# A change to a kernel

A Trainium2 kernel in raw Bass. Each change is traced through the code before it is run; then its result is given, and at the end why.

## The inputs

From the reference program:

~~~python
D_MODEL = 2048
BATCH = 1
SEQ = 256
DEPTH = 2
MIX_WIDTH = 2048
CONV_WIDTH = 1024
CONV_KERNEL = 31
MOBA_HEADS = 8
MOBA_HEAD_DIM = 128
MOBA_WIDTH = MOBA_HEADS * MOBA_HEAD_DIM
MOBA_BLOCK = 256
MOBA_TOPK = 3
MOBA_QCHUNK = 32
EVEN_IN = 3 * CONV_WIDTH + 4 * MOBA_WIDTH
DSA_HEADS = 16
DSA_HEAD_DIM = 128
DSA_WIDTH = DSA_HEADS * DSA_HEAD_DIM
Q_LORA = 512
KV_LORA = 256
IDX_HEADS = 16
IDX_DIM = 64
DSA_TOPK_MAX = 256
DSA_QCHUNK = 128
ODD_IN = Q_LORA + KV_LORA + IDX_DIM + IDX_HEADS + DSA_WIDTH
N_EVEN = (DEPTH + 1) // 2
N_ODD = DEPTH // 2
EPS = 1e-6
CHUNK = 64
N_MIXERS = 3
DA_HEAD_DIM = 128
DA_HEADS = D_MODEL // (2 * DA_HEAD_DIM)
DA_VALUE_DIM = 2 * DA_HEAD_DIM
Q_BLOCK = 128
S5_GROUP = 16
S5_GROUPS = D_MODEL // S5_GROUP
S5_STATE = 64
S5_DT_MIN = 0.001
S5_DT_MAX = 0.1
RET_QK_DIM = 256
RET_HEADS = D_MODEL // RET_QK_DIM
RET_V_DIM = 2 * RET_QK_DIM
ROPE_BASE = 10000.0
D_FF = 4 * D_MODEL
N_A = (DEPTH + N_MIXERS - 1) // N_MIXERS
N_C = DEPTH // N_MIXERS
def setup_inputs(seed=0):
    out = dict(first_inputs(seed))
    for name, value in second_inputs(seed + 1).items():
        if name != "x":
            out[name + "_2"] = value
    return out
def setup_inputs(seed=0):
    import zlib
    import numpy as np
    out = dict(_drawn_inputs(seed))
    spreads = {}
    factors = {'even_norm': 6.215,
     'even_b_glu': 7.424,
     'even_b_dw': 4.061,
     'even_conv_ln_g': 6.694,
     'even_conv_ln_b': 7.648,
     'even_b_pw': 4.753,
     'odd_norm': 3.673,
     'odd_q_norm': 5.036,
     'odd_kv_norm': 8.0,
     'odd_ik_ln_g': 5.045,
     'odd_ik_ln_b': 5.931,
     'norm_mlp_2': 2.677,
     'norm_final_2': 7.773,
     'a_subln_2': 3.842,
     'b_a_re_2': 64.0,
     'b_a_im_2': 35.128,
     'b_log_dt_2': 40.256,
     'b_b_re_2': 49.576,
     'b_b_im_2': 49.48,
     'b_c_re_2': 50.024,
     'b_c_im_2': 48.88}
    for name, (base, spread) in spreads.items():
        noise = np.random.default_rng([zlib.crc32(name.encode()), seed]).standard_normal(out[name].shape)
        drawn = base * np.exp(spread * noise) if base else spread * noise
        out[name] = jnp.asarray(drawn.astype(out[name].dtype))
    for name, factor in factors.items():
        out[name] = (out[name] * factor).astype(out[name].dtype)
    return out
~~~

## The kernel

This version passes the check below. Parts that the changes do not touch are left out, as marked.

~~~python
from contextlib import ExitStack
import itertools
import math
import numpy as np
import concourse.bass as bass
from concourse import mybir
ALU = mybir.AluOpType
ACT = mybir.ActivationFunctionType
AX = mybir.AxisListType
F32 = mybir.dt.float32
F32R = mybir.dt.float32r
I32 = mybir.dt.int32
# ... lines 13 to 34 left out
    def up(self, key, by=1):
        self.n += by
        self.at[key] = self.n
        return self.sem, by
# ... lines 39 to 46 left out
def build_program(nc, t):
    top = ExitStack()
    signals = []
    def sb(name, shape, dt=F32, ctx=top):
        return ctx.enter_context(nc.sbuf_tensor(name, shape, dt))
    def sig(name):
        signals.append(Signal(top.enter_context(nc.semaphore(f"s_{name}"))))
        return signals[-1]
# ... lines 55 to 60 left out
    WT = [sb("WT1", [128, 2, 4, 128], ctx=ctx)]
# ... lines 62 to 68 left out
    RD = [sb("RD2", [128, 2, 4, 160], ctx=ctx)]
# ... lines 70 to 74 left out
    A1h = sb("A1h", [128, 16, 256], F32R, ctx)
    A1l = sb("A1l", [128, 16, 256], F32R, ctx)
    ctx.close()
    HT = sb("HT", [128, 16, 256])
    US = sb("US", [128, 64, 64])
    CV = sb("CV", [128, 640])
    CID = sb("CID", [128, 256])
# ... lines 82 to 85 left out
    G = [top.enter_context(nc.psum_tensor(f"G{i}", [128, 512], F32)) for i in range(4)]
    TB = [top.enter_context(nc.psum_tensor(f"T{i}", [128, 512], F32)) for i in range(4)]
    PARITY = CV[:, NCOLS:NCOLS + 2]
    IDENT = CID[:, 0:128]
# ... lines 90 to 170 left out
    VAR5 = sb("VAR5", [128, 3072], ctx=ctxs)
    TCF, TSF = (t.rearrange("p a b -> p (a b)") for t in (TC[:, :, :], TS[:, :, :]))
    BR = [TCF[:, 1024 * i:1024 * i + 1024] for i in range(2)]
    T1, T2 = (TCF[:, 2048 + 512 * i:2560 + 512 * i].rearrange("p (a b) -> p a b", b=16) for i in range(2))
# ... lines 175 to 180 left out
    CDQ = [VAR5[:, 512 * i:512 * i + 512].rearrange("p (a b) -> p a b", b=128) for i in range(2)]
    CTM = [VAR5[:, 1024 + 512 * i:1536 + 512 * i].rearrange("p (a b) -> p a b", b=32) for i in range(2)]
    CTD = [VAR5[:, 2048 + 256 * i:2304 + 256 * i].rearrange("p (a b) -> p a b", b=16) for i in range(2)]
    MG, YG = ([VAR5[:, 512 * n + 256 * i:512 * n + 256 * i + 256] for i in range(2)] for n in (2, 3))
# ... lines 185 to 191 stand in the diff
    HPI = NS[:, 20:21]
    WT = [LAM[:, :, :, :].rearrange("p a b c -> p (a b c)").rearrange("p (a b c) -> p a b c", a=2, b=4)] + WT
# ... lines 194 to 200 stand in the diff
        RE = [sb(f"RE{i}{j}", [128, 512], ctx=ctx) for j in range(2)]
        SQ = [sb(f"SQ{i}{j}", [128, 512], ctx=ctx) for j in range(2)]
        B.append((sb(f"Bh{i}1", [128, 8, 256], F32R, ctx), sb(f"Bl{i}1", [128, 8, 256], F32R, ctx)))
# ... lines 204 to 208 left out
    WB = [sb(f"WB{i}", [128, 2, 4, 128], ctx=ctx) for i in range(2)]
    FD = [sb(f"FD{i}", [128, 4, 128], ctx=ctx) for i in range(2)]
    RD = [sb(f"RD{i}", [128, 2, 4, 160], ctx=ctx) for i in range(2)] + RD + [sb("RD3", [128, 2, 4, 160], ctx=ctx)]
    ZZ = [sb(f"ZZ{i}", [128, 2, 256], ctx=ctx) for i in range(2)]
    XX = [sb(f"XX{i}", [128, 2, 2, 256], ctx=ctx) for i in range(2)]
# ... lines 214 to 230 left out
    def weights(tag, w, K, n0, N=512, fm=False, first=0, steps=0, split=True):
# ... lines 232 to 234 left out
        bank = next(turn) if split else 2
        G_of[tag] = G[bank:bank + 2]
# ... lines 237 to 285 left out
    for i in range(4):
        weights(f"gl{i}", t["b_w_glu_2"][0], 2048, 512 * i, steps=1)
# ... lines 288 to 316 left out
    n_h = sig("n_h")
# ... lines 318 to 347 left out
    t_arg = sig("t_arg")
    t_tab = sig("t_tab")
    w_back = [sig(f"w_back{i}") for i in range(2)]
# ... lines 351 to 358 stand in the diff
    k_back = [sig(f"k_back{i}") for i in range(2)]
    mg = sig("mg")
    wt_t, wt_c = sig("wt_t"), sig("wt_c")
# ... lines 362 to 367 left out
    x_sum = sig("x_sum")
    fd_mm = sig("fd_mm")
    y_mm = sig("y_mm")
    gelu = sig("gelu")
    g_hi = sig("g_hi")
    g_low = sig("g_low")
# ... lines 374 to 381 stand in the diff
        return v.rearrange("p (k j) -> p j k", j=4)
    def block_bank(a):
        return G[a] if a < 2 else TB[2 + a % 2]
    def whole_bank(tag, i):
        return w_read[last_half(tag)] if i else bank0[tag]
    def x_ready(tag):
# ... lines 388 to 394 stand in the diff
    FIRST = [("turn", p) for p in range(2, 8)]
    STATS = [("turn", p) for p in range(4, 8)] + [("sq", 0), ("sq", 1), ("sq", 2), ("sq", 3), ("scale", 0), None, None,
                                                  ("rows", 0), ("gate", 0)]
# ... lines 398 to 417 left out
    def pe(e):
# ... lines 419 to 423 left out
        def beside(steps):
            side[0] = itertools.chain(side[0], steps)
# ... lines 426 to 428 left out
        def mm(out, lhsT, rhs, start, stop):
            return e.matmul(out, lhsT, rhs, start=start, stop=stop, skip_group_check=True)
        def gemm(tag, Ah, Al, ready=None, soon=None, at=2):
            kts, N, fm, order = SHAPE[tag]
            B, pair = G_of[tag], G.index(G_of[tag][0]) // 2
# ... lines 434 to 438 left out
            for h in range(kts // 2):
                n = next(half)
                e.wait_ge(*w_lo[n])
                for j in range(2):
                    kt = order[h // 2] + 2 * (h % 2) + j
                    if ready is not None:
                        ready(kt)
# ... lines 446 to 448 left out
                    if fm:
                        for s in range(4):
                            o = B[s // 2][:, 256 * (s % 2):256 * (s % 2) + 256]
                            ws = slice(128 * s, 128 * s + 128)
                            if fresh[0]:
                                fresh[0] = False
                                mm(o[:, 0:128], hi[:, ws], Ah[:, kt, 0:128], begin, False)
                                mm(o[:, 128:256], hi[:, ws], Ah[:, kt, 128:256], False, False)
                            else:
                                mm(o, hi[:, ws], Ah[:, kt, :], begin and s % 2 == 0, False)
                            mm(o, hi[:, ws], Al[:, kt, :], False, False)
                            m = mm(o, lo[:, ws], Ah[:, kt, :], False, end)
                            if end and s == 1:
                                m.then_inc(*bank0.up(tag))
                    else:
                        for i in range(2):
                            o = B[i][:, 0:N]
                            tk = slice(128 * i, 128 * i + 128)
                            mm(o, Ah[:, kt, tk], hi, begin, False)
                            mm(o, Ah[:, kt, tk], lo, False, False)
                            m = mm(o, Al[:, kt, tk], hi, False, end)
# ... lines 470 to 477 left out
        def gemm_by_tokens(tag, Ah, Al):
            N, B, pair = SHAPE[tag][1], G_of[tag], G.index(G_of[tag][0]) // 2
# ... lines 480 to 483 left out
            for i in range(2):
                o, tk = B[i][:, 0:N], slice(128 * i, 128 * i + 128)
                for kt in range(2 * RS):
                    n, j = ns[kt // 2], kt % 2
# ... lines 488 to 490 left out
                    mm(o, Ah[:, kt, tk], hi, kt == 0, False)
                    mm(o, Ah[:, kt, tk], lo, False, False)
                    m = mm(o, Al[:, kt, tk], hi, False, kt == 2 * RS - 1)
# ... lines 494 to 497 left out
        def norm_turn(ph, p):
            T = TB[2 + p % 2]
            if p >= 2:
                e.wait_ge(*(n_h if ph == "s" else n_l)[ph, p - 2])
# ... lines 502 to 517 left out
        def turn_p(T, p, key):
# ... lines 519 to 521 left out
            e.transpose(T[:, 256:384], p[:, 256:384], IDENT).then_inc(*p_t.up(key))
# ... lines 523 to 537 left out
        def a_ready(ph):
            def ready(kt):
                if kt % 2 == 0:
                    e.wait_ge(*n_l[ph, kt // 2])
# ... lines 542 to 551 left out
        def heads_e():
            for steps in HEADS_E:
                for what, h in steps:
# ... lines 555 to 565 left out
                    elif what == "mean":
                        e.wait_ge(*a_step["quads_y"])
                        mm(TB[1][:, 0:256], ONES, QS, True, True).then_inc(*t_mm.up(("ln", what)))
# ... lines 569 to 576 left out
                    elif what == "scores":
# ... lines 578 to 584 left out
                        mm(T[:, 128:384], QTe[:, h, 128:256], KTe[:, h, :], True, True).then_inc(*s_mm.up(("e", h)))
# ... lines 586 to 589 left out
                    elif what == "pv":
# ... lines 591 to 597 left out
                        mm(T[:, 128:256], Ve[:, 1, 128 * h:128 * h + 128], pT[:, 256:384], False, True).then_inc(
# ... lines 599 to 606 left out
        def pw_ready(kt):
            if kt % 2 == 0:
                e.wait_ge(*o_l["pw", kt // 2])
        def eo_ready(kt):
            if kt % 2 == 0:
                e.wait_ge(*(o_l["e", kt - 8 + 1] if kt >= 8 else o_l["ya", kt // 2]))
# ... lines 613 to 644 left out
        def q_ready(kt):
            if kt % 2 == 0:
                e.wait_ge(*o_l["cq", kt // 2])
# ... lines 648 to 652 left out
        def index_o():
            for h in range(16):
# ... lines 655 to 663 left out
                mm(T[:, 128:384], q[:, 128:256], k, True, True).then_inc(*s_mm.up(("ix", h)))
# ... lines 665 to 669 left out
        def round_o(heads):
            if "scores" in heads:
# ... lines 672 to 677 left out
                mm(T[:, 128:384], QTo[:, h, 128:256], k, True, True).then_inc(*s_mm.up(("o", h)))
# ... lines 679 to 691 left out
            if "keys" in heads:
# ... lines 693 to 698 left out
                mm(T[:, 0:256], w[:, 1, :], CKT[:, 1, :], False, True).then_inc(*k_mm.up(h))
# ... lines 700 to 704 left out
            if "pv" in heads:
# ... lines 706 to 712 left out
                mm(T[:, 128:256], V[:, 1, :], pT[:, 256:384], False, True).then_inc(*pv_mm.up(("o", h)))
# ... lines 714 to 742 left out
        for i in range(4):
            if i == 1:
                e.wait_ge(*k_c[15])
            gemm(f"oo{i}", A2ho, A2lo, None if i else (lambda kt: e.wait_ge(*o_l["o", kt])))
            beside(norm_block("a", i, f"oo{i}"))
        finish()
        def rescale():
            for what, k in (s or ("", 0) for s in RESCALE):
                if what == "exps":
                    e.wait_ge(*d_step["dots"])
                    mm(TB[2][:, 0:2], ONES, L[:, 0:2], True, True).then_inc(*t_mm.up("lam"))
# ... lines 754 to 758 left out
        def scores_a(i):
            Q, K = Qb[i % 2], Kb[i % 2]
            for h in (2 * i, 2 * i + 1):
                for u in range(2):
# ... lines 763 to 769 left out
                    mm(TB[u][:, 128:384], Q[:, c, 128:256], K[:, c, :], True, True).then_inc(*s_mm.up(("a", h, u)))
                    yield
        def outputs_a(i):
# ... lines 773 to 780 left out
            for h in hs:
# ... lines 782 to 788 left out
                mm(T[:, 0:256], pT[:, 0:128], v0, True, False)
                mm(T[:, 256:512], pT[:, 128:256], v0, False, False)
                mm(T[:, 256:512], pT[:, 256:384], v1, False, True).then_inc(*pv_mm.up(("a", h)))
                yield
            for h in hs:
                T = TB[h % 2]
                e.wait_ge(*o_d["a", h])
                for j in range(2):
                    for k in range(2):
                        m = e.transpose(T[:, 256 * j + 128 * k:256 * j + 128 * k + 128],
                                        OA[h % 2][:, k, 128 * j:128 * j + 128], IDENT)
# ... lines 800 to 803 left out
        for i in range(4):
            gemm(f"aq{i}", A1h, A1l, None if i else a_ready("a"))
            gemm(f"ak{i}", A1h, A1l)
            finish()
            beside(scores_a(i))
            gemm(f"av{i}", A1h, A1l)
            finish()
            beside(outputs_a(i))
        def ao_ready(kt):
            if kt % 2 == 0:
                e.wait_ge(*o_l["a", kt // 2])
# ... lines 815 to 818 left out
        def mlp(l, Ah, Al, ph, last=None):
            Bh, Bl = MLP[l][0:2]
            for s in range(9):
# ... lines 822 to 824 left out
                if s > 0:
                    o = (s - 1) % 2
                    for i in range(4):
# ... lines 828 to 830 left out
                        gemm(f"m{l}d{s - 1}{i}", Bh[o], Bl[o],
                             None if i else (lambda kt, s=s: kt % 2 or e.wait_ge(*m_l[l, s - 1, kt // 2])))
# ... lines 833 to 837 left out
        def turn_c():
            for n in range(C_STEPS[3] + 1):
                if n in C_STEPS:
# ... lines 841 to 844 left out
                    for i in range(2):
                        for c in range(4):
                            m = e.transpose(TB[2 + i][:, 128 * c:128 * c + 128], CDQ[i][:, c, :], IDENT)
# ... lines 848 to 850 left out
        def turn_w(a):
# ... lines 852 to 857 left out
            for i in range(2):
                for m in range(4):
                    tk = e.transpose(G[2 + i][:, 128 * m:128 * m + 128], WB[a % 2][:, i, m, :], IDENT)
            tk.then_inc(*wt_t.up(a))
        def within(a):
            T, W, R = block_bank(a), WB[a % 2], RD[a % 4]
# ... lines 864 to 867 left out
            else:
                e.wait_ge(*(n_h["s", 4 + a] if a < 4 else f_c[a - 2]))
            if a == 0:
                e.wait_ge(*eye["d"])
            for i in range(2):
                for m in range(4):
                    mm(T[32 * m:32 * m + 32, 0:128], W[:, i, m, 96:128], R[:, i, m, 0:128], i == 0, False)
            for m in range(4):
                tk = mm(T[32 * m:32 * m + 32, 0:32], IDENT[:, 32 * m:32 * m + 32], DD[:, a, :], False, True)
            tk.then_inc(*f_mm.up(a))
        def drive(a):
# ... lines 879 to 883 left out
            for i in range(2):
                for m in range(4):
                    tk = mm(T[:, 256 * i + 64 * m:256 * i + 64 * m + 64], WT[a % 2][:, i, m, :], US[:, 4 * a + m, :],
                            True, True)
            tk.then_inc(*b_mm.up(a))
# ... lines 889 to 905 stand in the diff
        beside(turn_c())
        mlp(0, A1h, A1l, "s", first_blocks)
        turn_w(0)
        rows("s", TB[1])
        turn_w(1)
        for a in range(16):
            drive(a)
# ... lines 913 to 928 stand in the diff
        mlp(1, A3h, A3l, None)
    def act(e):
        half, split, limit, side = itertools.count(), [0], [BEFORE_GL], [iter(())]
# ... lines 932 to 934 left out
        def beside(steps):
            side[0] = itertools.chain(side[0], steps)
# ... lines 937 to 939 left out
        def fn(out, in_, func, scale=1.0, bias=0.0):
            return e.activation(out, in_, func, scale=scale, bias=bias)
        def copy(out, in_, scale=1.0):
            return e.activation(out, in_, ACT.Copy, scale=scale, bias=0.0)
        def summed(out, in_, func, total, bias=0.0):
            return e.activation(out, in_, func, scale=1.0, bias=bias, accum_out=total)
        def split_next():
# ... lines 947 to 949 left out
            N = chunks[c][1][1]
# ... lines 951 to 954 left out
            copy(WH[:, n % RS, 0:2 * N], RAW[:, c % NR, h * 2 * N:(h + 1) * 2 * N]).then_inc(*w_hi.up(n))
        def gemm(tag, soon=None):
            for h in range(SHAPE[tag][0] // 2):
                n = next(half)
                while split[0] < min(n + RS, limit[0]):
                    split_next()
                if soon is not None and h == 2:
                    soon()
                step(STEPS[tag])
        def norm_high(ph, p, Ah, gains):
            T = pairs(TB[2 + p % 2][:, :])
            e.wait_ge(*n_t[ph, p])
            if ph == "s":
                for j in range(2):
                    a = copy(Ah[:, 2 * p + j, :].rearrange("p (j k) -> p j k", j=4),
                             T[:, j, :].rearrange("p (k j) -> p j k", j=4), gains(2 * p + j))
                a.then_inc(*n_h.up((ph, p)))
                return
            copy(Ah[:, 2 * p, :], T[:, 0, :], gains(2 * p))
            copy(Ah[:, 2 * p + 1, :], T[:, 1, :], gains(2 * p + 1)).then_inc(*n_h.up((ph, p)))
# ... lines 975 to 991 left out
        def root(tmp, m, key):
            e.wait_ge(*d_step[key, "mean"])
            fn(tmp, m, ACT.Sqrt).then_inc(*a_step.up((key, "root")))
# ... lines 995 to 1000 left out
        def high(hi, src, *ready):
            for w in ready:
                e.wait_ge(*w)
            return copy(hi, src)
        def take_fm(tag, dst, c0):
            for i in range(2):
                e.wait_ge(*whole_bank(tag, i))
                copy(dst[:, c0 + 2 * i:c0 + 2 * i + 2, :], pairs(G_of[tag][i][:, :])).then_inc(*ev_a.up((tag, i)))
        def take_tm(tag, dst, n0, ready):
            for i in range(2):
# ... lines 1011 to 1013 left out
                copy(dst[:, i, n0:n0 + 512], G_of[tag][i][:, :], RC[i]).then_inc(*ev_a.up((tag, i)))
        def silu_fm(tag, dst, c0):
            for i in range(2):
                o = dst[:, c0 + 2 * i:c0 + 2 * i + 2, :]
                e.wait_ge(*ev_d[tag, i])
                fn(o, o, ACT.Silu).then_inc(*act2.up((tag, i)))
        e.dma_start(IDENT, t["consts"][:, 0:128]).then_inc(*c_id.up("c", 16))
# ... lines 1021 to 1024 left out
        for p in range(4):
            norm_high("e", p, A1h, even_gain)
# ... lines 1027 to 1030 left out
        def gate(nb):
            for i in range(2):
                e.wait_ge(*ev_d[f"gt{nb}", i])
                for j in range(2):
                    s = 2 * i + j
                    a = fn(SG[:, s, :], SG[:, s, :], ACT.Sigmoid, bias=col("b_glu", 8 + 4 * nb + s))
# ... lines 1037 to 1061 left out
        def heads_e():
            for steps in HEADS_E:
                for what, h in steps:
                    if what in ("quads_y", "quads_sq"):
# ... lines 1066 to 1068 left out
                        copy(QS, TB[0][:, 0:256]).then_inc(*a_step.up(what))
                    elif what == "center":
                        e.wait_ge(*d_step["center", h])
                        fn(GA[:, h:h + 4, :], Y[:, h:h + 4, :], ACT.Square).then_inc(*a_step.up(("ln", h)))
                    elif what == "var":
                        root(LNV[1], LNV[0], "ln")
                    elif what == "silu":
                        e.wait_ge(*d_step["ln_out", h // 4 * 4])
                        fn(Y[:, h, :], Y[:, h, :], ACT.Silu, col("ln_g", h), col("ln_b", h)).then_inc(
# ... lines 1078 to 1080 left out
                    elif what == "split":
                        for k in (h, h + 2):
# ... lines 1083 to 1085 left out
                            copy(PWh[:, k:k + 2, :], Y[:, k:k + 2, :]).then_inc(*o_h.up(("pw", k // 2)))
                    elif what == "scores":
                        exps(SC[:, h % 2, :], 8 + 8 * (h % 2), ("e", h))
                    elif what == "turn":
# ... lines 1090 to 1092 left out
                        copy(SC[:, 2 + h % 2, :], TB[2][:, 0:384]).then_inc(*p_c.up(("e", h)))
                    elif what == "pv":
                        e.wait_ge(*o_d["e", h])
                        copy(A2he[:, 8 + h, :], BG[:, h, :]).then_inc(*o_h.up(("e", h)))
# ... lines 1097 to 1105 left out
        for nb in range(2):
            gemm(f"pw{nb}")
            for i in range(2):
                c = 4 * nb + 2 * i
                e.wait_ge(*ev_d[f"pw{nb}", i])
                copy(A2he[:, c:c + 2, :], GA[:, c:c + 2, :]).then_inc(*o_h.up(("ya", c // 2)))
# ... lines 1112 to 1119 left out
        for i in range(2):
# ... lines 1121 to 1126 left out
            copy(IW[:, i, :], T[:, 320:336], NS[:, 16 + i:17 + i]).then_inc(*ev_a.up(("ckv", i)))
# ... lines 1128 to 1134 left out
        def prep_o():
            for what in PREP_O:
# ... lines 1137 to 1156 left out
                elif what == "turn_ckv":
                    e.wait_ge(*t_mm["ckv"])
                    copy(CKT[:, :, :], pairs(TB[2][:, :])).then_inc(*a_step.up("ckt"))
                elif what == "turn_ik":
                    e.wait_ge(*t_mm["ik"])
                    fn(IKT, TB[3][:, 0:256], ACT.Identity, col("ik_g"), col("ik_b")).then_inc(*a_step.up("ik"))
# ... lines 1163 to 1173 left out
        def round_o(heads):
            if "weights" in heads:
# ... lines 1176 to 1181 left out
                copy(UKT[h % 2], G[1][:, 0:256].rearrange("p (a b) -> p a b", b=128)).then_inc(*uk_c.up(h))
            if "keys" in heads:
# ... lines 1184 to 1187 left out
                copy(KTo[h % 2], G[0][:, 0:256]).then_inc(*k_c.up(h))
            if "turn" in heads:
# ... lines 1190 to 1193 left out
                copy(PT[h % 2], TB[1][:, 0:384]).then_inc(*p_c.up(("o", h)))
# ... lines 1195 to 1197 left out
            if "pv" in heads:
                h = heads["pv"]
                e.wait_ge(*o_d["o", h])
                copy(A2ho[:, h, :], GT[:, h, :]).then_inc(*o_h.up(("o", h)))
            if "values" in heads:
# ... lines 1203 to 1206 left out
                copy(VO[h % 2], TB[2][:, 0:256].rearrange("p (a b) -> p a b", b=128)).then_inc(*v_c.up(h))
# ... lines 1208 to 1235 left out
        def rescale():
            for what, k in (s or ("", 0) for s in RESCALE):
                if what == "sq":
                    squares("a2", k, d_step["x", k])
                elif what == "exps":
                    e.wait_ge(*t_mm["lam"])
                    fn(L[:, 2:4], TB[2][:, 0:2], ACT.Exp).then_inc(*a_step.up("lam"))
# ... lines 1243 to 1250 left out
        def outputs_a(i):
# ... lines 1252 to 1254 left out
            for h in hs:
# ... lines 1256 to 1258 left out
                copy(PTa[h % 2][:, :], TB[2][:, 0:384]).then_inc(*p_c.up(("a", h)))
                yield
            for h in hs:
# ... lines 1262 to 1265 left out
                copy(O[:, :, :], pairs(TB[3][:, :])).then_inc(*a_step.up(("oa", h)))
# ... lines 1267 to 1270 left out
            for h in hs:
                e.wait_ge(*o_t["a", h])
                for j in range(2):
                    a = copy(A2ha[:, 2 * h + j, :], TB[h % 2][:, 256 * j:256 * j + 256], SUBG[:, j:j + 1])
# ... lines 1275 to 1290 left out
        for i in range(4):
            gemm(f"ao{i}")
            beside(norm_block("m0", i, f"ao{i}", A1h, mlp_gain(0)))
        finish()
        root(NS[:, 10:12], NS[:, 8:10], "m0")
        def mlp(l, ph, Ah, gains, last=None):
            Bh, Bl, RE, SQ = MLP[l]
            for s in range(9):
                if s < 8:
                    for nb in range(2):
                        tag = f"m{l}u{s}{nb}"
                        gemm(tag)
                        for i in range(2):
# ... lines 1304 to 1307 left out
                            fn(pairs(RE[i][:, :]), pairs(G_of[tag][i][:, :]), ACT.Relu).then_inc(*m_relu.up((tag, i)))
# ... lines 1309 to 1311 left out
                            copy(Bh[s % 2][:, k:k + 2, :], pairs(SQ[i][:, :])).then_inc(*m_h.up((l, s, k // 2)))
# ... lines 1313 to 1318 left out
        def params():
            for n in range(T_STEPS[3] + 1):
                if n == 30:
                    e.wait_ge(*d_step["fq"])
                    fn(aw[4], aw[3], ACT.Sin)
                    fn(aw[5], aw[3], ACT.Sin, 0.5).then_inc(*a_step.up("sin"))
                if n - 8 in C_STEPS:
# ... lines 1326 to 1329 left out
                    for i in range(2):
                        T = TB[2 + i][:, :].rearrange("p (a b) -> p a b", b=32)
                        copy(CTM[i], T)
                        copy(CTD[i][0:64], T[0:64, :, 0:16])
                        a = copy(CTD[i][64:128], T[64:128, :, 16:32])
# ... lines 1335 to 1338 left out
        def tables(q):
# ... lines 1340 to 1347 left out
            fn(v, k, ACT.Abs).then_inc(*t_tab.up((q, 2)))
# ... lines 1349 to 1352 left out
            fn(k, k, ACT.Sin, 2 * math.pi * (1 - 2e-7))
            yield
            fn(v, v, ACT.Sin, -2 * math.pi, HPI).then_inc(*t_tab.up((q, 3)))
        def turned(a):
# ... lines 1357 to 1359 left out
            for i in range(2):
                c = copy(WT[a % 2][:, i, :, :], G[2 + i][:, :].rearrange("p (a b) -> p a b", b=128))
            c.then_inc(*wt_c.up(a))
        def within(a):
# ... lines 1364 to 1366 left out
            copy(KD[a % 2], block_bank(a)[:, 0:128]).then_inc(*f_c.up(a))
        def decay(a):
            if a >= 2:
                e.wait_ge(*scan[a - 2])
            for m in range(4):
                d = copy(MG[a % 2][:, 64 * m:64 * m + 64], KEEP[:, :], M4[:, 4 * a + m:4 * a + m + 1])
            d.then_inc(*mg.up(a))
# ... lines 1374 to 1384 stand in the diff
            within(0)
        beside(params())
        mlp(0, "s", HT, lambda k: col("norm_mix", 16 + k), first_matrices)
# ... lines 1388 to 1392 left out
        for a in range(16):
            if a < 15:
                decay(a + 1)
            if a >= 2:
                gelu_of(a - 2)
            if 1 <= a < 15:
                turned(a + 1)
                within(a + 1)
            if a == 12:
# ... lines 1402 to 1421 stand in the diff
            yield
        beside(last_tiles())
        for b in range(4):
            gemm(f"gl{b}")
            if b == 0:
                e.dma_start(GR2[:, :], t["final2_row"]).then_inc(*c_row2.up("c", 16))
            for i in range(2):
                e.wait_ge(*whole_bank(f"gl{b}", i))
                if b:
                    e.wait_ge(*x_up[f"gg{b - 1}", i])
                copy(VL[i][:, :], G_of[f"gl{b}"][i][:, :]).then_inc(*ev_a.up((f"gl{b}", i)))
            gemm(f"gg{b}")
            for i in range(2):
                e.wait_ge(*whole_bank(f"gg{b}", i))
                fn(SGt[i][:, :], G_of[f"gg{b}"][i][:, :], ACT.Sigmoid).then_inc(*ev_a.up((f"gg{b}", i)))
# ... lines 1437 to 1440 left out
        for i in range(2):
# ... lines 1442 to 1445 left out
            fn(NS[:, 10 + i:11 + i], NS[:, 8 + i:9 + i], ACT.Sqrt).then_inc(*a_step.up((("f", i), "root")))
            e.wait_ge(*d_step["f", "r", i])
            for k in (0, 1):
                xs = X[:, i, 512 * k:512 * k + 512]
                e.wait_ge(*gain[k, i])
                copy(xs, xs, RC[i]).then_inc(*fin_a.up((k, i)))
    def dve(e):
# ... lines 1453 to 1456 left out
        def beside(steps):
            side[0] = itertools.chain(side[0], steps)
# ... lines 1459 to 1461 left out
        def tt(out, a, b, op):
            return e.tensor_tensor(out, a, b, op)
# ... lines 1464 to 1472 left out
        def split_next():
# ... lines 1474 to 1476 left out
            N = chunks[c][1][1]
            hi = WH[:, n % RS, 0:2 * N].bitcast(F32)
            e.wait_ge(*w_hi[n])
            tt(WL[:, n % RS, 0:2 * N], RAW[:, c % NR, h * 2 * N:(h + 1) * 2 * N], hi, ALU.subtract).then_inc(*w_lo.up(n))
        def gemm(tag, soon=None):
            for h in range(SHAPE[tag][0] // 2):
                n = next(half)
                while split[0] < min(n + RS, limit[0]):
                    split_next()
                if soon is not None and h == 2:
                    soon()
                step(STEPS[tag])
        def norm_low(ph, p, Ah, Al, gains):
            T = pairs(TB[2 + p % 2][:, :])
            e.wait_ge(*n_h[ph, p])
            for j in range(2):
                k = 2 * p + j
                d = stt(Al[:, k, :], T[:, j, :], gains(k), Ah[:, k, :].bitcast(F32), ALU.mult, ALU.subtract)
# ... lines 1495 to 1517 left out
        def rows_diagonal(ph):
            for i in range(2):
                d = ts(DG[:, 128 * i:128 * i + 128], IDENT, NS[:, 12 + i:13 + i], None, ALU.mult)
# ... lines 1521 to 1917 left out
        def mlp(l, ph, Ah, Al, gains, after=None):
# ... lines 1919 to 1966 left out
        def s5_params():
# ... lines 1968 to 2004 left out
            then(tt(cim, cim, t1, ALU.subtract))
# ... lines 2006 to 2010 left out
            for i, (p, q, op) in enumerate(((B0, B1, ALU.subtract), (B1, B0, ALU.add))):
                for h in range(2):
                    hs = slice(32 * h, 32 * h + 32)
# ... lines 2014 to 2026 left out
            for n, (x, y) in ((2, (1, 1)), (3, (2, 1)), (4, (2, 2))):
                then(tt(t1, pw[x][1], pw[y][1], ALU.mult))
                then(tt(pw[n][0], pw[x][0], pw[y][0], ALU.mult))
                then(tt(pw[n][0], pw[n][0], t1, ALU.subtract))
# ... lines 2031 to 2048 left out
            return v[:, 4 * a:4 * a + 4, :].rearrange("p a b -> p (a b)").unsqueeze(1).to_broadcast([128, 2, 256])
        def chain(a):
            n, B, W, Zz = a % 2, pairs(TB[a % 2][:, :]), XX[a % 2][:, 0, :, :], ZZ[a % 2]
            e.wait_ge(*b_mm[a])
# ... lines 2053 to 2060 stand in the diff
            tt(W[:, 0, :], W[:, 0, :], Zz[:, 1, :], ALU.add).then_inc(*b_sum.up(a))
            e.wait_ge(*b_sum[a])
            e.wait_ge(*mg[a])
            for i in range(2):
                d = e.tensor_tensor_scan(Zz[:, i, :], MG[n], W[:, i, :], 0.0, ALU.mult, ALU.add)
            d.then_inc(*scan.up(a))
            e.wait_ge(*scan[a])
            tt(XX[n][:, 0, :, :], Zz[:, :, :], rot(TC, a), ALU.mult)
# ... lines 2069 to 2076 stand in the diff
        e.wait_ge(*r_mm["s"])
        for j in range(4):
            d = e.tensor_copy(RBS[32 * j:32 * j + 32, :], TB[1][32 * j:32 * j + 32, j:256:4])
        d.then_inc(*d_step.up("rbs"))
        for a in range(16):
            chain(a)
# ... lines 2083 to 2099 stand in the diff
            yield
        beside(last_tiles())
        for b in range(4):
            gemm(f"gl{b}")
# ... lines 2104 to 2137 left out
    def pool(e):
# ... lines 2139 to 2152 left out
        def tt(out, a, b, op):
            return e.tensor_tensor(out, a, b, op)
# ... lines 2155 to 2163 left out
        def sums(out, ops):
            for g in range(2):
                ps, cs = slice(64 * g, 64 * g + 64), slice(16 * g, 16 * g + 16)
                for i in range(2):
                    d = tt(out[ps, i, :, :].rearrange("p a (b c) -> p a b c", c=32)[:, :, :, cs],
                           TP[2 * i][ps], TP[2 * i + 1][ps], ops[i])
# ... lines 2170 to 2183 left out
        for a in range(16):
            m = slice(4 * a, 4 * a + 4)
# ... lines 2186 to 2190 left out
            sums(STW, (ALU.subtract, ALU.add)).then_inc(*p_gen.up(("w", a)))
# ... lines 2192 to 2201 left out
        for a in range(16):
            q, m = a // 4, slice(4 * (a % 4), 4 * (a % 4) + 4)
# ... lines 2204 to 2216 left out
            sums(STR[:, :, :, 32:160], (ALU.add, ALU.subtract)).then_inc(*p_gen.up(("r", a)))
            e.wait_ge(*p_gen["r", a])
            e.dma_start(SPR[a], STR).then_inc(*sp_r.up(a, 16))
        for m in range(4):
            if m:
                e.wait_ge(*eye[m - 1])
                tt(EYE, EYE, IDENT[:, 32 * m:32 * m + 32], ALU.add).then_inc(*eye.up(m))
            else:
                e.tensor_copy(EYE, IDENT[:, 0:32]).then_inc(*eye.up(m))
# ... lines 2226 to 2231 left out
        for q in range(4):
            m = slice(16 * q, 16 * q + 16)
            tt(TC[:, m, :], iota.unsqueeze(1).to_broadcast([128, 16, 64]),
               FQ[:, m].unsqueeze(2).to_broadcast([128, 16, 64]), ALU.mult).then_inc(*t_arg.up((q, 0)))
        for q in range(4):
            m = slice(16 * q, 16 * q + 16)
            e.wait_ge(*t_tab[q, 1])
            tt(TS[:, m, :], TC[:, m, :], TS[:, m, :], ALU.subtract).then_inc(*t_arg.up((q, 1)))
        e.wait_ge(*w_read[last_half("m0d63")])
        e.wait_ge(*m_l[0, 7, 3])
        for i in range(2):
            e.memset(FD[i][:, :, :], 0.0).then_inc(*zeros.up("fd"))
        def inputs(a):
# ... lines 2245 to 2259 stand in the diff
                old = c - NR
                e.wait_ge(*w_lo[half_of[old, 1]])
            e.dma_start(raw_view(c), chunks[c][0]).then_inc(*w_in[c % NR].up(c, 16))
# ... lines 2263 to 2282 left out
        def readout_matrices(a):
            if a >= 4:
                e.wait_ge(*y_mm[a - 4])
# ... lines 2286 to 2288 left out
            e.dma_start(RD[a % 4][:, :, :, :], SPR[a]).then_inc(*r_back[a % 4].up(a, 16))
        def stacks(b):
            e.wait_ge(*n_h["s", 2 * b + 1])
            e.dma_start(HD[b], HT[:, 4 * b:4 * b + 4, :]).then_inc(*h_out[b].up("c", 16))
            e.wait_ge(*h_out[b]["c"])
            v = HD[b].rearrange("(m c) a (j k) -> j c a m k", c=32, k=64)
            for j in range(4):
                e.dma_start(US[32 * j:32 * j + 32, 16 * b:16 * b + 16, :].rearrange("p (a m) k -> p a m k", m=4),
                            v[j]).then_inc(*stack[b].up(j, 16))
# ... lines 2298 to 2300 left out
        def blocks_placed(a):
# ... lines 2302 to 2304 left out
            else:
                e.wait_ge(*zeros["fd"])
            v = KR[a].rearrange("(m c) x -> c m x", c=32)
# ... lines 2308 to 2323 stand in the diff
                drive_matrices(a)
                readout_matrices(a)
            stacks(0)
            stacks(1)
# ... lines 2328 to 2357 stand in the diff
            if c == first_chunk["oo1"]:
                latent_weights(1)
            if c == first_chunk["gl0"]:
                s5()
            if not 0 <= c - first_chunk["gl0"] <= 4:
                load(c)
        ov = t["out"][0].rearrange("(i p) n -> p i n", p=128)
        for i in range(2):
            for n, (b, waits) in enumerate((((0, 2), (fin_a[0, i], fin_a[1, i])), ((2, 4), (fin_d[2, i],)))):
                for w in waits:
                    e.wait_ge(*w)
                cs = slice(512 * b[0], 512 * b[1])
# ... lines 2370 to 2407 left out
def kernel(**inputs):
# ... lines 2409 to 2439 left out
    t = {n: nc.dram_tensor(f"in_{n}", v.shape, _mybir.dt.from_np(v.dtype), kind="ExternalInput").ap()
         for n, v in arrays.items()}
    t["out"] = nc.dram_tensor("out_0", (1, 256, 2048), _mybir.dt.from_np(_np.dtype("float32")), kind="ExternalOutput").ap()
# ... lines 2443 to 2445 left out
~~~

## The check

Each version is built for the chip and then run in the instruction-level simulator with its race detector on. The run must end, and the outputs must be finite and agree with the reference within bounds. A version can fail by a data race, a semaphore race, a deadlock, NaN or inf, wrong values, a read of memory that it has not written, or a refusal by the build. The simulator fills memory that was never written with NaN and refuses most reads of bytes that still belong to an earlier tile.

## Change 1, to the kernel above

~~~diff
--- before.py
+++ after.py
@@ -185,7 +185,7 @@
     DD = VAR5[:, 0:512].rearrange("p (a b) -> p a b", b=32)
     KD = [VAR5[:, 512 + 128 * i:640 + 128 * i] for i in range(2)]
     EYE = VAR5[:, 768:800]
-    YB = [VAR5[:, 2048 + 256 * i:2304 + 256 * i] for i in range(4)]
+    ZX = [VAR5[:, 2048 + 512 * i:2560 + 512 * i].rearrange("p (i a b) -> p i a b", i=2, b=64) for i in range(2)]
     MAG = M4[:, :]
     FQ = ST[:, :]
     iota = CV[:, COLS["w_dw"]:COLS["w_dw"] + 64]
@@ -194,7 +194,6 @@
     SPW = nc.dram_tensor("s5_w", (16, 128, 2, 4, 128), F32, kind="Internal").ap()
     HD = nc.dram_tensor("s5_h", (4, 128, 4, 256), F32, kind="Internal").ap()
     KR = nc.dram_tensor("s5_k", (16, 128, 128), F32, kind="Internal").ap()
-    YD = nc.dram_tensor("s5_y", (16, 4, 32, 4, 64), F32, kind="Internal").ap()
     SPR = nc.dram_tensor("s5_r", (16, 128, 2, 4, 160), F32, kind="Internal").ap()
     def mlp_memory(i, ctx):
         B = [(sb(f"Bh{i}0", [128, 8, 256], F32R, ctx), sb(f"Bl{i}0", [128, 8, 256], F32R, ctx))]
@@ -351,8 +350,7 @@
     r_back = [sig(f"r_back{i}") for i in range(4)]
     h_out = [sig(f"h_out{i}") for i in range(4)]
     stack = [sig(f"stack{i}") for i in range(4)]
-    y_out = [sig(f"y_out{i}") for i in range(2)]
-    y_back = [sig(f"y_back{i}") for i in range(4)]
+    y_t = sig("y_t")
     u_sc = sig("u_sc")
     eye = sig("eye")
     k_out = [sig(f"k_out{i}") for i in range(2)]
@@ -374,8 +372,6 @@
     gain = sig("gain")
     fin_a, fin_d = sig("fin_a"), sig("fin_d")
     out_done = [sig(f"out{i}") for i in range(4)]
-    def by_pair(v):
-        return v.rearrange("p (a b) -> p a b", b=64)
     def by_phase(v):
         return v.rearrange("p (j k) -> p j k", j=4)
     def in_time(v):
@@ -388,7 +384,7 @@
         return (x_up if tag[:2] == "gg" else ev_d)[tag, 1]
     def taken(tag, i):
         if tag == "s5_y":
-            return gelu[14 + i]
+            return g_low[14 + i]
         if tag == "s5_w":
             return wt_c[15]
         return ev_a[tag, i] if (tag, i) in ev_a.at else ev_d[tag, i]
@@ -889,17 +885,30 @@
         def feed(a):
             e.wait_ge(*k_back[a % 2][a])
             if a >= 2:
-                e.wait_ge(*gelu[a - 2])
-            for m in range(4):
-                tk = mm(G[a % 2][:, 64 * m:64 * m + 64], FD[a % 2][:, m, :], US[:, 4 * a + m, :], m == 0, False)
+                e.wait_ge(*g_low[a - 2])
+            for h in range(2):
+                for g in range(2):
+                    m = 2 * g + h
+                    tk = mm(G[a % 2][64 * g:64 * g + 64, 128 * h:128 * h + 128], US[:, 4 * a + m, :], FD[a % 2][:, m, :],
+                            h == 0, False)
             tk.then_inc(*fd_mm.up(a))
         def readout(a):
             e.wait_ge(*x_sum[a])
-            for m in range(4):
+            for h in range(2):
                 for i in range(2):
-                    tk = mm(G[a % 2][:, 64 * m + 1:64 * m + 64], RD[a % 4][:, i, m, 32:160], ZZ[a % 2][:, i, 64 * m:64 * m + 63],
-                            False, i == 1)
+                    for g in range(2):
+                        m = 2 * g + h
+                        tk = mm(G[a % 2][64 * g:64 * g + 64, 128 * h:128 * h + 128], ZX[a % 2][:, i, m, :],
+                                RD[a % 4][:, i, m, 32:160], False, i == 1)
             tk.then_inc(*y_mm.up(a))
+        def turn_y(a):
+            e.wait_ge(*gelu[a])
+            T, Yg = G[a % 2], YG[a % 2]
+            for j in range(4):
+                for g in range(2):
+                    ps = slice(64 * g, 64 * g + 64)
+                    tk = mm(T[ps, 256 + 64 * j:320 + 64 * j], Yg[ps, 64 * j:64 * j + 64], IDENT[ps, ps], True, True)
+            tk.then_inc(*y_t.up(a))
         def first_blocks():
             within(0)
             within(1)
@@ -913,16 +922,24 @@
             if 1 <= a < 15:
                 turn_w(a + 1)
                 within(a + 1)
+            if a >= 2:
+                turn_y(a - 2)
             if a:
                 feed(a - 1)
                 readout(a - 1)
-        def last_readout():
+        turn_y(14)
+        def last_tiles():
+            yield
             feed(15)
             readout(15)
+            yield
+            yield
+            turn_y(15)
+            yield
+        beside(last_tiles())
         on_pair[0], on_pair[1] = "s5_y", "s5_w"
         for i in range(4):
-            gemm(f"gl{i}", A1h, A1l, None if i else (lambda kt: e.wait_ge(*g_low[kt])),
-                 None if i else last_readout, 1)
+            gemm(f"gl{i}", A1h, A1l, None if i else (lambda kt: e.wait_ge(*g_low[kt])))
             gemm(f"gg{i}", A1h, A1l)
             beside(norm_block("m1", i, f"gg{i}"))
         finish()
@@ -1374,11 +1391,12 @@
         def gelu_of(a):
             e.wait_ge(*y_mm[a])
             if a >= 2:
-                e.wait_ge(*y_out[a % 2][a - 2])
-            fn(YG[a % 2], G[a % 2][:, 0:256], ACT.Gelu_apprx_tanh).then_inc(*gelu.up(a))
+                e.wait_ge(*y_t[a - 2])
+            fn(YG[a % 2].rearrange("p (j h c) -> p h j c", j=4, h=2),
+               G[a % 2][:, 0:256].rearrange("p (h j c) -> p h j c", h=2, j=4), ACT.Gelu_apprx_tanh).then_inc(*gelu.up(a))
         def high_tile(a):
-            e.wait_ge(*y_back[a % 4][a])
-            copy(in_time(A1h[:, a, :]), by_phase(YB[a % 4])).then_inc(*g_hi.up(a))
+            e.wait_ge(*y_t[a])
+            copy(in_time(A1h[:, a, :]), by_phase(G[a % 2][:, 256:512])).then_inc(*g_hi.up(a))
         def first_matrices():
             root(NS[:, 10:12], NS[:, 8:10], "s")
             turned(0)
@@ -1402,20 +1420,16 @@
                 limit[0] = first_half("gl0") + 2
                 for _ in range(2):
                     split_next()
-            if a >= 5:
-                high_tile(a - 5)
+            if a >= 2:
+                high_tile(a - 2)
         limit[0] = len(halves)
         gelu_of(14)
-        high_tile(11)
-        e.wait_ge(*y_mm[14])
+        high_tile(14)
         for _ in range(RS - 2):
             split_next()
-        high_tile(12)
-        gelu_of(15)
-        high_tile(13)
         def last_tiles():
             yield
-            high_tile(14)
+            gelu_of(15)
             yield
             yield
             high_tile(15)
@@ -2053,8 +2067,6 @@
             if a >= 2:
                 e.wait_ge(*x_sum[a - 2])
             tt(W, B, rot(TC, a), ALU.mult)
-            if a >= 2:
-                e.wait_ge(*y_mm[a - 2])
             tt(Zz[:, :, :], B, rot(TS, a), ALU.mult).then_inc(*b_rot.up(a))
             e.wait_ge(*b_rot[a])
             tt(W[:, 1, :], W[:, 1, :], Zz[:, 0, :], ALU.subtract)
@@ -2069,8 +2081,8 @@
             tt(XX[n][:, 1, :, :], Zz[:, :, :], rot(TS, a), ALU.mult).then_inc(*x_rot.up(a))
         def low_tile(a):
             e.wait_ge(*g_hi[a])
-            tt(in_time(A1l[:, a, :]), by_phase(YB[a % 4]), in_time(A1h[:, a, :]).bitcast(F32), ALU.subtract).then_inc(
-                *g_low.up(a))
+            tt(in_time(A1l[:, a, :]), by_phase(G[a % 2][:, 256:512]), in_time(A1h[:, a, :]).bitcast(F32),
+               ALU.subtract).then_inc(*g_low.up(a))
         for i in range(2):
             d = ts(DG[:, 128 * i:128 * i + 128], IDENT, NS[:, 12 + i:13 + i], None, ALU.mult)
         d.then_inc(*d_step.up(("s", "dg")))
@@ -2083,17 +2095,14 @@
             if a in (14, 15):
                 limit[0] = first_half("gl0") + 2
                 split_next()
-            if a >= 5:
-                low_tile(a - 5)
-        low_tile(11)
+            if a >= 2:
+                low_tile(a - 2)
         limit[0] = len(halves)
+        low_tile(14)
         for _ in range(RS - 2):
             split_next()
-        low_tile(12)
-        low_tile(13)
         def last_tiles():
             yield
-            low_tile(14)
             yield
             yield
             low_tile(15)
@@ -2245,15 +2254,20 @@
             m = slice(4 * a, 4 * a + 4)
             e.wait_ge(*stack[a // 4][3])
             tt(US[:, m, :], US[:, m, :], RBS[:, :].unsqueeze(1).to_broadcast([128, 4, 64]), ALU.mult).then_inc(*u_sc.up(a))
+        for i in range(2):
+            e.memset(ZX[i][:, :, :, 0:1], 0.0)
         e.wait_ge(*d_step["rbs"])
         inputs(0)
         for a in range(16):
             if a < 15:
                 inputs(a + 1)
             e.wait_ge(*x_rot[a])
-            x, z = ZZ[a % 2][:, :, :].rearrange("p i (a b) -> p i a b", b=64), XX[a % 2][:, :, :, :].rearrange("p i h (a b) -> p i h a b", b=64)
-            tt(x[:, 0, :, :], z[:, 0, 0], z[:, 1, 1], ALU.subtract)
-            tt(x[:, 1, :, :], z[:, 0, 1], z[:, 1, 0], ALU.add).then_inc(*x_sum.up(a))
+            if a >= 2:
+                e.wait_ge(*y_mm[a - 2])
+            x = ZX[a % 2][:, :, :, 1:64]
+            z = XX[a % 2][:, :, :, :].rearrange("p i h (a b) -> p i h a b", b=64)[:, :, :, :, 0:63]
+            tt(x[:, 0], z[:, 0, 0], z[:, 1, 1], ALU.subtract)
+            tt(x[:, 1], z[:, 0, 1], z[:, 1, 0], ALU.add).then_inc(*x_sum.up(a))
     def sp(e):
         def load(c):
             if c >= NR:
@@ -2308,16 +2322,6 @@
             for j in range(4):
                 e.dma_start(FD[a % 2][32 * j:32 * j + 32, :, 32 * j:128], v[:, :, 0:128 - 32 * j]).then_inc(
                     *k_back[a % 2].up(a, 16))
-        def gelu_out(a):
-            e.wait_ge(*gelu[a])
-            v = YD[a].rearrange("m c j k -> j c m k")
-            for j in range(4):
-                e.dma_start(v[j], by_pair(YG[a % 2][32 * j:32 * j + 32, :])).then_inc(*y_out[a % 2].up(a, 16))
-        def gelu_back(a):
-            e.wait_ge(*y_out[a % 2][a])
-            if a >= 4:
-                e.wait_ge(*g_low[a - 4])
-            e.dma_start(YB[a % 4], YD[a].rearrange("m c j k -> (m c) (j k)")).then_inc(*y_back[a % 4].up(a, 16))
         def s5():
             gl0, gg0 = first_chunk["gl0"], first_chunk["gg0"]
             for a in range(2):
@@ -2328,30 +2332,25 @@
             stacks(2)
             readout_matrices(2)
             readout_matrices(3)
-            for a in range(20):
-                if 2 <= a < 16:
+            for a in range(16):
+                if a >= 2:
                     blocks_placed(a)
                 if a < 14:
                     drive_matrices(a + 2)
                 if a == 0:
-                    stacks(3)
                     blocks_out(0)
                     blocks_out(1)
-                if a == 1:
                     blocks_placed(0)
                     blocks_placed(1)
+                if a == 1:
+                    stacks(3)
                 if 2 <= a < 14:
                     readout_matrices(a + 2)
-                if a >= 4:
-                    gelu_back(a - 4)
-                if 3 <= a < 19:
-                    gelu_out(a - 3)
                 if 1 <= a < 15:
                     blocks_out(a + 1)
                 if a in (3, 5, 7, 9):
                     load(gl0 + (a - 3) // 2)
-                if a == 17:
-                    load(gg0)
+            load(gg0)
         for c in range(NR, len(chunks)):
             if c == first_chunk["gate1"]:
                 latent_weights(0)
~~~

### Trace

1. Diff in order.
   - Names: `YB` at VAR5 2048..3071 becomes `ZX`, two [128,2,4,64] views. `YD`, `y_out`, `y_back` and `by_pair` go; `y_t` comes. `taken("s5_y")` returns `g_low[14+i]`.
   - PE: `feed` and `readout` swap operands, so time lies on the partitions of `G[a%2]` columns 0..255. `turn_y` writes columns 256..511. `last_tiles` replaces `last_readout`.
   - ACT: `gelu_of` permutes into `YG`. `high_tile` reads PSUM, now for a-2. The `y_mm[14]` wait goes.
   - DVE: `chain` loses the `y_mm` wait. `low_tile` reads PSUM.
   - Pool: column 0 of `ZX` is zeroed, and the sums go to `ZX` behind `y_mm[a-2]`.
   - SP: the gelu DMAs go, `stacks(3)` moves to a=1, `blocks_placed(0)` and `(1)` to a=0, and `load(gg0)` after the loop.

2. Space. `ZX[1]` ends at 2048+512+512 = 3072, the end of `VAR5`. 512/(2·64) = 4, so `ZX` is [128,2,4,64]. `CTD` (2048..2559) lies under it. ACT fills `CTD` for the matrix generation, and the Pool loops over `sums` precede the memset in program order with `wait_ge(*p_gen["r", a])` after each trip. The views on lines 175 to 180 are left out.

3. Accumulation in `feed`. Output is `G[64g:64g+64, 128h:128h+128]`, lhsT `US[:,4a+m,:]` is [128,64], rhs `FD[:,m,:]` is [128,128]: shapes agree. Does the second start erase the first product? The Trainium skill (PSUM) says that the clear covers the bank times the written quadrants. (h=0,g=0) clears quadrants 0,1; (h=0,g=1) clears 2,3; h=1 finds clear bits and overwrites columns 128..255. `readout` then adds over all 256 columns with start False. Nothing is erased.

4. Time row 0. Formerly the readout skipped output column 0. Now partition 0 of each group receives `ZX[...,0]` times `RD`. `e.memset(ZX[i][:, :, :, 0:1], 0.0)` writes exactly those columns for both buffers before the first `x_sum`, and later sums touch only 1:64. `ZX[...,1:64]` takes `z[...,0:63]`, the former shift. RD columns 32:160 are the ones read before. The value is right and none is unwritten.

5. Permutation. PSUM column is 128h+32j+c at partition 64g+k. The GELU output view places it at `YG` column 64j+32h+c. `turn_y` computes out[64g+p, 64j+k] = YG[64g+k, 64j+p], so the partition is 64g+32h+c = 32m+c and the column 64j+k. The removed DMA delivered `(m c) (j k)`: identical. `by_phase` then reads j,k as before.

6. `turn_y` as an instruction. lhsT and IDENT begin at partition 0 or 64, output at the same, K=M=64: start partitions match tiles (0,0) and (64,64). Do the two row tiles collide in one bank? The Trainium skill quotes AWS as forbidding different row tiles in one bank at the same time, yet its measured error is for one bank times one quadrant, and different quadrants are stated to be allowed by the HW team. g=0 writes quadrants 0,1 and g=1 writes 2,3. Successive j of one g share a row tile. This is the riskiest hardware point; the quadrant split closes it, with some doubt left by the quotation.

7. Chain on bank `G[a%2]`. `feed(a)` waits `g_low[a-2]`; `readout` raises `y_mm[a]`; ACT reads and raises `gelu[a]`; `turn_y` waits it and raises `y_t[a]`; ACT `high_tile` waits it and raises `g_hi`; DVE waits it and raises `g_low`. Each access is ordered after the last by another engine. `turn_y`'s start flags fall after `readout(a)` closed and before `feed(a+2)` opened, so no open sum loses bits. For a=0,1 the older user is `within(a)`; `k_back[a]` follows the KR copy of KD, which follows `f_c[a]`.

8. Buffer reuse. `YG[a%2]` is rewritten after `y_t[a-2]`, its only reader. `ZX[a%2]` is rewritten after `y_mm[a-2]`. `ZZ` is now private to DVE, so the dropped wait guards nothing; the earlier readers of `ZZ` raised `x_rot`, and later DVE completions (`b_rot[a-1]`) were waited for. `XX` still has `x_sum[a-2]`.

9. Operand rules. `low_tile` has one PSUM and one SBUF input. GELU views have three free dimensions of 2,4,32. Pool reads `XX` and writes `ZX`, both SBUF, patterns [4,63]. All legal.

10. Middle trip a=7. PE: drive(7), turn_w(8), within(8), turn_y(5), feed(6), readout(6). turn_y(5) needs gelu[5], given by ACT in trip 7 before it waits for turn_w(8); gelu[5] needs y_mm[5] from PE trip 6. feed(6) needs g_low[4], DVE trip 6, after chain(6), which needs b_mm[6] from PE trip 6. Pool trip 7 waits y_mm[5]. SP trip 7 waits work of PE trip 6, then blocks_out(8) needs within(8), which precedes PE's wait on k_back[6], already placed. No cycle.

11. SP start. `blocks_placed(0)` and `(1)` need the KR copies just issued and `zeros["fd"]`, which Pool raises without SP data. `stacks(3)` at a=1 precedes u_sc[12], wanted by drive(12). Formerly it preceded blocks_out(0); nothing in the first trips uses it. `load(gg0)` holds back no tile, since tiles no longer use SP.

12. The end. PE trip 15 does turn_y(13), feed(14), readout(14), then turn_y(14) waits gelu[14], which ACT gives before high_tile(14). Generator steps on PE: second step feed/readout(15), fourth turn_y(15). ACT: second gelu_of(15), fourth high_tile(15); DVE: fourth low_tile(15). With `steps=1` per half and eight halves in gl0, turn_y(15) comes in half 3, well before kt=15 is wanted if the order ascends; `order` and `step` are left out. Splits run RS halves ahead, so half 3 is not starved. `g_low` covers 0..15.

13. Does `taken` block gl0 on g_low[15]? The old `gelu[15]` depended on a readout inside gl0 as well, so gl0 must be on pair 1 (wt_c[15]) and gg0 on G[0],G[1]. There g_low[14] and g_low[15] are the last reads of those banks.

14. The `y_mm[14]` wait removed on ACT is implied by `gelu_of(14)`. Tiles written earlier into `A1h` follow the PE's own m0 gemms through `y_t`. The placement of `HT` and `US` after `ctx.close()` is partly unseen; tile a is written only after feed(a) has finished, so an aligned overlay would hold too.

15. Forecast: no fault found. The riskiest new access is the two-row-tile `turn_y` into the bank shared with the sums, closed by disjoint quadrants and by `e.wait_ge(*gelu[a])` with `e.wait_ge(*g_low[a - 2])`. A pass is expected.

Verdict before the run: it passes the check (chance of passing: 77 in 100).

### Result

The version passed the check.

## Why change 1 passed

A near version failed with a data race:

~~~text
PsumBankConflict: PSUM bank conflict (core 0): PE WRITE(T2) and the earlier Activation READ(T2) both use PSUM bank 6, partitions 0-31, and nothing orders them: the earlier instruction is Activation instruction #1235 and engine PE is only synchronized with Activation instructions through #1233.
Prior Instruction I-4722 : ACT Activation wait:S[s_y_t]>=1 out=[dt.float32r@A1h_set:[[4096, 128], [1, 4], [4, 64]]] in=[dt.float32@T2_set+256:[[512, 128], [1, 256]], 0, 1, 0] func=ActivationFunctionType.Copy  update:S[s_g_hi]++1
[cut]
~~~

From that version to this one:

~~~diff
--- before.py
+++ after.py
@@ -385,5 +385,5 @@
     def taken(tag, i):
         if tag == "s5_y":
-            return gelu[14 + i]
+            return g_low[14 + i]
         if tag == "s5_w":
             return wt_c[15]
@@ -886,5 +886,5 @@
             e.wait_ge(*k_back[a % 2][a])
             if a >= 2:
-                e.wait_ge(*gelu[a - 2])
+                e.wait_ge(*g_low[a - 2])
             for h in range(2):
                 for g in range(2):
@@ -904,6 +904,5 @@
         def turn_y(a):
             e.wait_ge(*gelu[a])
-            e.wait_ge(*(n_h["s", 6 + a] if a < 2 else g_low[a - 2]))
-            T, Yg = TB[2 + a % 2], YG[a % 2]
+            T, Yg = G[a % 2], YG[a % 2]
             for j in range(4):
                 for g in range(2):
@@ -1398,5 +1397,5 @@
         def high_tile(a):
             e.wait_ge(*y_t[a])
-            copy(in_time(A1h[:, a, :]), by_phase(TB[2 + a % 2][:, 256:512])).then_inc(*g_hi.up(a))
+            copy(in_time(A1h[:, a, :]), by_phase(G[a % 2][:, 256:512])).then_inc(*g_hi.up(a))
         def first_matrices():
             root(NS[:, 10:12], NS[:, 8:10], "s")
@@ -2083,5 +2082,5 @@
         def low_tile(a):
             e.wait_ge(*g_hi[a])
-            tt(in_time(A1l[:, a, :]), by_phase(TB[2 + a % 2][:, 256:512]), in_time(A1h[:, a, :]).bitcast(F32),
+            tt(in_time(A1l[:, a, :]), by_phase(G[a % 2][:, 256:512]), in_time(A1h[:, a, :]).bitcast(F32),
                ALU.subtract).then_inc(*g_low.up(a))
         for i in range(2):
~~~

The riskiest point is where the turned tile waits in PSUM while ACT and then DVE read it. PE must not write that bank in the meantime. Here `turn_y` writes `G[a % 2]`, columns 256 to 511. The next PE writer of that bank is `feed(a + 2)`, which holds at `e.wait_ge(*g_low[a - 2])`, and `g_low` rises only after `low_tile`, the last reader. For tiles 14 and 15, `taken` returns `g_low[14 + i]` to the gemm that next takes the pair.

The near version kept the turned tile in `TB[2 + a % 2]`. `block_bank` gives that same bank to `within(a)` for every a from 2 on, and for a of 4 or more its printed wait in that branch is `f_c[a - 2]`, which says nothing of `high_tile`. The message shows ACT reading T2+256 behind `s_y_t>=1`, so tile 0, and an unordered PE write to bank 6, partitions 0-31. The writer is likely `within(4)`, whose first product goes to `T[0:32, 0:128]`. The columns differ, but the checker counts bank and partitions. This matches the Trainium skill's PSUM page, which guards by bank and quadrant.

In `G`, `block_bank` places only a = 0 and 1, and `k_back` orders `feed(0)` and `feed(1)` after those reads.

The trace in hindsight. Step 7 decided it: it followed the bank from `feed` through `gelu`, `y_t`, `g_hi` and `g_low` back to `feed(a + 2)`, and named `within(a)` as the older user for a = 0 and 1. Step 13 closed the hand-over to the later gemm, inferring the pair of gl0 from the old wait. Steps 2, 12 and 14 leaned partly on left-out lines: the views on lines 175 to 180, `order` and `step`, and the placement of `HT` and `US`. The pass settles those doubts for the simulator only. The doubt in step 6, two row tiles writing different quadrants of one bank, was accepted by the simulator but is not run on a chip.

To carry over. When a result stays in PSUM for other engines to read, list every PE writer of that whole bank, through helpers such as `block_bank` too, and check that the next one waits for the last reader even if its columns differ.
